# A change to a kernel

A Trainium2 kernel in raw Bass. Each change is traced through the code before it is run; then its result is given, and at the end why.

## The inputs

From the reference program:

~~~python
D_MODEL = 1024
BATCH = 1
SEQ = 128
DEPTH = 2
DEC_BATCH = 1
DEC_SEQ = 512
PAST_LEN = 128
GRID_W = 64
POS_BASE = 10000.0
EPS = 1e-6
A_HEADS = 4
A_DK = 128
A_DV = 128
A_DIM = A_HEADS * A_DV
SHORT_CONV = 7
CHUNK = 64
B_CH = D_MODEL // 2
B_CONV = 31
MIX_WIDTH = A_DIM + B_CH
P_AB = 4 * A_DIM + 4 * A_HEADS + 2 * B_CH
C_GROUPS = 8
PEER_HEADS = 8
PEER_KEYS = 128
PEER_N = PEER_KEYS * PEER_KEYS
PEER_DK = 128
PEER_TOPK = 16
PEER_BLOCK = 128
kernel_name = 'hybrid_deltanet_conformer_fnet_peer_diffusion_step'
F32 = jnp.float32
_drawn_inputs = setup_inputs
def setup_inputs(seed: int = 0) -> dict:
    key = jax.random.key(seed)
    ks = jax.random.split(key, 32)
    ne = (DEPTH + 1) // 2
    no = DEPTH // 2
    nrm = lambda i, shape, scale: jax.random.normal(ks[i], shape, F32) * scale
    dt = jnp.exp(jax.random.uniform(ks[12], (ne, 2, A_HEADS), F32, math.log(1e-3), math.log(0.1)))
    return {
        'x_prompt': nrm(0, (BATCH, SEQ, D_MODEL), 1.0),
        'x_sample': nrm(1, (DEC_BATCH, DEC_SEQ, D_MODEL), 1.0),
        'state_delta': nrm(2, (DEC_BATCH, ne, 2, A_HEADS, A_DK, A_DV), 0.1),
        'c': nrm(3, (DEC_BATCH, D_MODEL), 1.0),
        'c_ctx': nrm(4, (D_MODEL,), 1.0),
        'ada_w': nrm(5, (DEPTH, D_MODEL, 6 * D_MODEL), 0.5 * D_MODEL ** -0.5),
        'ada_b': nrm(6, (DEPTH, 6 * D_MODEL), 0.02),
        'norm1_g': 1.0 + nrm(7, (DEPTH, D_MODEL), 0.02),
        'norm2_g': 1.0 + nrm(8, (DEPTH, D_MODEL), 0.02),
        'w_in_ab': nrm(9, (ne, D_MODEL, P_AB), D_MODEL ** -0.5),
        'conv_qkv_w': nrm(10, (ne, SHORT_CONV, 3 * A_DIM), SHORT_CONV ** -0.5),
        'a_log': jnp.log(jax.random.uniform(ks[11], (ne, 2, A_HEADS), F32, 1.0, 16.0)),
        'dt_bias': dt + jnp.log(-jnp.expm1(-dt)),
        'delta_norm_g': 1.0 + nrm(13, (ne, A_DV), 0.02),
        'conf_dw_w': nrm(14, (ne, B_CONV, B_CH), B_CONV ** -0.5),
        'conf_dw_b': nrm(15, (ne, B_CH), 0.02),
        'conf_ln_g': 1.0 + nrm(16, (ne, B_CH), 0.02),
        'conf_ln_b': nrm(17, (ne, B_CH), 0.02),
        'w_out_ab': nrm(18, (ne, MIX_WIDTH, D_MODEL), MIX_WIDTH ** -0.5),
        'w_out_c': nrm(19, (no, D_MODEL, D_MODEL), D_MODEL ** -0.5),
        'peer_wq': nrm(20, (DEPTH, D_MODEL, PEER_HEADS * 2 * PEER_DK), D_MODEL ** -0.5),
        'peer_k1': nrm(21, (DEPTH, PEER_HEADS, PEER_KEYS, PEER_DK), PEER_DK ** -0.5),
        'peer_k2': nrm(22, (DEPTH, PEER_HEADS, PEER_KEYS, PEER_DK), PEER_DK ** -0.5),
        'peer_u': nrm(23, (DEPTH, PEER_N, D_MODEL), D_MODEL ** -0.5),
        'peer_v': nrm(24, (DEPTH, PEER_N, D_MODEL), 0.5),
        'final_norm_g': 1.0 + nrm(25, (D_MODEL,), 0.02),
    }
def setup_inputs(seed=0):
    import zlib
    import numpy as np
    out = dict(_drawn_inputs(seed))
    spreads = {}
    factors = {'state_delta': 5.589,
     'norm2_g': 19.276,
     'delta_norm_g': 75.809,
     'conf_dw_b': 5.543,
     'conf_ln_g': 74.504,
     'conf_ln_b': 75.687,
     'final_norm_g': 23.697}
    for name, (base, spread) in spreads.items():
        noise = np.random.default_rng([zlib.crc32(name.encode()), seed]).standard_normal(out[name].shape)
        drawn = base * np.exp(spread * noise) if base else spread * noise
        out[name] = jnp.asarray(drawn.astype(out[name].dtype))
    for name, factor in factors.items():
        out[name] = (out[name] * factor).astype(out[name].dtype)
    return out
~~~

## The kernel

This version passes the check below. Parts that the changes do not touch are left out, as marked.

~~~python
from contextlib import ExitStack
import numpy as np
import concourse.bass as bass
from concourse import mybir
F32 = mybir.dt.float32
F32R = mybir.dt.float32r
U32 = mybir.dt.uint32
ALU = mybir.AluOpType
ACT = mybir.ActivationFunctionType
AX = mybir.AxisListType
P = 128
D = 1024
NC = D // P
S_CTX, S_DEC = 128, 512
T = S_CTX + S_DEC
TILES = T // P
# ... lines 17 to 21 left out
HEADS = 4
# ... lines 23 to 53 left out
    def wait(self, n=None):
# ... lines 55 to 62 left out
    def wait(self, n=None):
# ... lines 64 to 69 left out
def load_stage(nc, m, d):
    sm = Sems(nc, "load")
    loaded, added = sm("loaded"), sm("added")
    with nc.sbuf_tensor("pos", [P, NC, S_DEC], F32) as pos:
        with nc.Block() as block:
            @block.sync
            def _(sp):
                for dst, src in ((m["xT"], d["xT"]), (m["mats"], d["mats"]), (m["gains"], d["gains"]),
                                 (pos, d["pos"])):
                    sp.dma_start(dst[:], src).then_inc(loaded, 16)
# ... lines 80 to 91 left out
class Modulation:
# ... lines 93 to 117 left out
    def turn(self, pe):
        k = 2 * self.count
        pe.wait_ge(self.rows_ready, 1)
        for b in range(SLAB // P):
            mm = self.nc.tensor.transpose(self.mod_ps[:, b, :], self.rows[0:k, b * P:(b + 1) * P], self.m["mats"][0:k, IDENT, 0:k])
        mm.then_inc(self.turned, 1)
    def finish(self, dve):
# ... lines 125 to 128 left out
        st.link(self.nc.vector.tensor_tensor(
            m["mod"][:, l].rearrange("p a c k -> p (a c) k")[:, cols].rearrange("p (n b) k -> p b n k", b=b),
            self.mod_ps[:].rearrange("p b (n k) -> p b n k", k=2),
            m["adab"][:, l, cols].rearrange("p (n b) -> p b n", b=b).unsqueeze(3).to_broadcast([P, b, self.count, 2]), ALU.add))
        parts = range(self.first * SLAB // D, (self.first + self.count) * SLAB // D)
        for n in range(2):
            if 1 + 3 * n in parts:
                st.link(self.nc.vector.scalar_tensor_tensor(
                    out=m["amul"][:, l, n], in0=m["mod"][:, l, 1 + 3 * n], scalar=1.0,
                    in1=m["gains"][:, 2 * l + n, :].unsqueeze(2).to_broadcast([P, NC, 2]), op0=ALU.add, op1=ALU.mult))
def ada_stage(nc, m, d):
    sm = Sems(nc, "ada")
# ... lines 141 to 172 left out
def norm_stage(nc, m, tag, mul, add, out):
    sm = Sems(nc, tag)
# ... lines 175 to 178 left out
    with nc.sbuf_tensor(tag + "sq", [P, 2, T], F32) as sq, nc.sbuf_tensor(tag + "var", [P, T], F32) as var, \
# ... lines 180 to 182 left out
        with nc.Block() as block:
# ... lines 184 to 199 left out
            def _(dve):
                st = Steps(dve, steps)
                dve.wait_ge(sq_used, NC)
                for (a, b), ps in zip(SEGS, (ssA, ssB)):
                    nc.vector.tensor_scalar(var[:, a:b], ps[:, 0:b - a], 1.0 / D, EPS, ALU.mult, ALU.add).then_inc(var_ready, 1)
                dve.wait_ge(std_ready, 1)
                st.link(nc.vector.reciprocal(var[:], rstd[:]))
                for c in range(NC):
                    st.link(nc.vector.tensor_tensor(xn[:, c % 2, :], xT[:, c, :], var[:], ALU.mult))
                    if c >= 2:
                        dve.wait_ge(h_used, (16 if final else 1) * (c - 1))
                    for k, (a, b) in enumerate(SEGS):
                        nc.vector.tensor_scalar(h[:, c % 2, a:b], xn[:, c % 2, a:b], mul(c, k), add(c, k),
                                                ALU.mult, ALU.add if add(c, k) is not None else ALU.bypass).then_inc(h_ready, 1)
# ... lines 214 to 255 left out
    sm = Sems(nc, tag)
# ... lines 257 to 326 left out
def copy_out(nc, dst, first=0):
    def evacuate(n, j, ps):
        return nc.scalar.copy(halves(dst[:, bass.ds(n + first, 1), :].rearrange("p o t -> p (o t)")), ps[:, :, 0:HALF])
    return evacuate
def add_to_x(nc, m, gate):
    def evacuate(n, j, ps):
        for half, a, b, k in PIECES:
            x = m["xT"][:, bass.ds(n, 1), a:b].rearrange("p o t -> p (o t)")
            g = gate[:, bass.ds(n, 1), k:k + 1].rearrange("p o t -> p (o t)")
            last = nc.vector.scalar_tensor_tensor(out=x, in0=ps[:, half, a - half * HALF:b - half * HALF], scalar=g, in1=x,
                                                  op0=ALU.mult, op1=ALU.add)
# ... lines 338 to 345 left out
def experts_in_stage(nc, m, tag, d, l, hi, lo, q_dram, a_dram, g_dram):
    sm = Sems(nc, tag)
# ... lines 348 to 351 left out
        sm(x) for x in ("keys_full", "q_full", "scored", "s_taken", "steps", "exp_ready", "exp_done", "ready", "turned",
                        "t_taken", "g_stored"))
    USES = TILE_BLOCKS // 2
    REST = P - TILES * TILE_BLOCKS
    with ExitStack() as es:
        sb = lambda n, shape, dt=F32: es.enter_context(nc.sbuf_tensor(tag + n, shape, dt))
# ... lines 358 to 376 left out
        bank = [es.enter_context(nc.psum_tensor(f"{tag}bank{k}", [P, QUAD, P], F32)) for k in range(4)]
        ident, iota = m["mats"][:, IDENT, :], m["mats"][:, IOTA, :]
# ... lines 379 to 382 left out
        def _(sp):
# ... lines 384 to 390 left out
            with sp.Fori(0, TILES) as t:
# ... lines 392 to 397 left out
            for b in range(REST):
                load(TILES, b)
        @block.tensor
        def _(pe):
# ... lines 402 to 414 left out
            with pe.Fori(0, TILES) as t:
                for b in range(TILE_BLOCKS):
# ... lines 417 to 426 left out
                    if b == 12:
                        pe.wait_ge(ready, t + 2)
                        for w, src in enumerate((rows[:, 0, :], rows[:, 1, :], gate[:].rearrange("p h k -> p (h k)"))):
                            mm = nc.tensor.transpose(bank[2][:, w, :], src, ident)
                        mm.then_inc(turned, 1)
            for b in range(REST):
                products(TILES, b)
        @block.scalar
        def _(act):
# ... lines 436 to 449 left out
            with act.Fori(0, TILES) as t:
                for b in range(TILE_BLOCKS):
# ... lines 452 to 464 left out
                    if b == 9:
                        act.wait_ge(exp_ready, t + 1)
                        nc.scalar.activation(ex[:], ex[:], ACT.Exp).then_inc(exp_done, 1)
# ... lines 468 to 477 left out
            for b in range(REST):
                if b + 1 < REST:
                    split_hi(TILES, b + 1)
                take(TILES, b)
            for j in range(2):
                act.wait_ge(stored[j], 16 * (P // 2 + 1))
            act.wait_ge(g_stored, (16 * STORES) * (TILES + 1))
        @block.vector
        def _(dve):
# ... lines 487 to 491 left out
            def one_hots(t, q):
                j, n, t0 = q % 2, q // 2, q * QUAD
                dve.wait_ge(made[j], t * (NQ // 2) + (n + 1))
                v.tensor_tensor(oh1[:, j], iota.unsqueeze(1).to_broadcast([P, QUAD, P]),
                                tops[:, 0, t0:t0 + QUAD].unsqueeze(2).to_broadcast([P, QUAD, P]), ALU.is_equal).then_inc(one1[j], 1)
                for k in range(QUAD):
                    last = v.tensor_scalar(oh2[:, j, k, :], iota, tops[:, 1, t0 + k:t0 + k + 1], tops[:, 2, t0 + k:t0 + k + 1],
                                           ALU.is_equal, ALU.mult)
                last.then_inc(one2[j], 1)
            split_lo(0, 0)
            with dve.Fori(0, TILES) as t:
# ... lines 503 to 521 left out
                def choose(w):
                    st.link(v.tensor_tensor(eq, pickf[:, w, :].unsqueeze(2).to_broadcast([P, P, TOPK]),
                                            iota[:, 0:TOPK].unsqueeze(1).to_broadcast([P, P, TOPK]), ALU.is_equal))
                    eq4 = eq.rearrange("p (h k) a -> p h k a", h=PEER_HEADS)
                    st.link(v.tensor_tensor(eq4, eq4, idxf[:, w:NSC:2, :].unsqueeze(2).to_broadcast([P, PEER_HEADS, TOPK, TOPK]), ALU.mult))
                    if w == 0:
                        dve.wait_ge(turned, t + 1)
                    st.link(v.tensor_reduce(rows[:, w, :], eq, AX.X, ALU.add))
                for b in range(TILE_BLOCKS):
# ... lines 531 to 540 left out
                    if b == 5:
                        st.wait()
                        st.done(v.tensor_copy(idxf[:], idx[:]))
                        v1 = val[:, 0:NSC:2, :].unsqueeze(3).to_broadcast([P, PEER_HEADS, TOPK, TOPK])
                        v2 = val[:, 1:NSC:2, :].unsqueeze(2).to_broadcast([P, PEER_HEADS, TOPK, TOPK])
# ... lines 546 to 549 left out
                    if b == 9:
                        st.wait()
                        v.tensor_tensor(ex[:], sv[:], sv[:, :, 0:1].to_broadcast([P, PEER_HEADS, TOPK]), ALU.subtract).then_inc(exp_ready, 1)
# ... lines 553 to 558 left out
                    if b == 11:
                        dve.wait_ge(exp_done, t + 1)
                        st.link(v.tensor_reduce(den[:], ex[:], AX.X, ALU.add))
                        st.link(v.reciprocal(rden[:], den[:]))
                        v.tensor_tensor(gate[:], ex[:], rden[:].unsqueeze(2).to_broadcast([P, PEER_HEADS, TOPK]), ALU.mult).then_inc(ready, 1)
# ... lines 564 to 566 left out
            for b in range(1, REST):
                split_lo(TILES, b)
    sm.close()
def experts_out_stage(nc, m, tag, v_dram, g_dram, a_dram, gate):
    sm = Sems(nc, tag)
# ... lines 572 to 577 left out
    with ExitStack() as es:
        sb = lambda n, shape, dt=F32: es.enter_context(nc.sbuf_tensor(tag + n, shape, dt))
# ... lines 580 to 589 left out
        def _(sp):
            credit(sp, v_split + w_ready + w_split + evac_done + chunk_done[0] + chunk_done[1])
            with sp.Fori(0, N_IT) as i:
                for s in range(2 * GRP):
# ... lines 594 to 597 left out
                    for k, src in enumerate((g_dram, a_dram)):
                        sp.dma_start(ga[:, r, k], src[bass.ds(i * 2 * GRP + s, 1)].rearrange("o p n -> p (o n)")).then_inc(g_full[r], 16)
# ... lines 600 to 617 left out
        def _(dve):
            def prepare(i, s):
# ... lines 620 to 622 left out
                nc.vector.tensor_tensor(w[:, r, :], ga[:, r, 0, :], ga[:, r, 1, :], ALU.mult).then_inc(w_ready[r], 1)
                dve.wait_ge(w_hi[r], u + 1)
                nc.vector.tensor_tensor(wlo[:, s, :], w[:, r, :], whi[:, s, :].bitcast(F32), ALU.subtract).then_inc(w_split[r], 1)
            def evacuate(i, grp, c):
# ... lines 627 to 629 left out
                for half, a, b, k in PIECES:
                    x = m["xT"][:, c, a:b]
                    last = nc.vector.scalar_tensor_tensor(out=x, in0=psums[j][:, half, a - half * HALF:b - half * HALF],
                                                          scalar=gate[:, c, k:k + 1], in1=x, op0=ALU.mult, op1=ALU.add)
# ... lines 634 to 670 left out
IDENT, IOTA, INCL, NMATS = 0, 1, 2, 4
STRICT, LEVEL = 0, 2
NMASKS = LEVEL + 2 * LEVELS
def constants():
    r, c = np.arange(P)[:, None], np.arange(P)[None, :]
    mats = [r == c, np.broadcast_to(c, (P, P)), r <= c, r >= c, r < c, r > c]
    for level in range(LEVELS):
# ... lines 678 to 680 left out
        mats += [lower, lower.T]
    mats = np.stack(mats, 1).astype(np.float32)
    return np.ascontiguousarray(mats[:, :NMATS]), np.ascontiguousarray(mats[:, NMATS:])
def col_a(t):
    return t if t < S_CTX else t + PAD_A
def decay_stage(nc, m, d, hi, lo, lg, beta, gcol):
    sm = Sems(nc, "decay")
    full, wsplit, rows_made, rows_taken, made, steps, act_steps, summed = (
        sm(x) for x in ("full", "wsplit", "rows_made", "rows_taken", "made", "steps", "act_steps", "summed"))
    K = 4 * HEADS
    with nc.sbuf_tensor("wab", [P, NC, 16], F32) as wab, nc.sbuf_tensor("wabhi", [P, NC, 16], F32R) as wabhi, \
            nc.sbuf_tensor("wablo", [P, NC, 16], F32R) as wablo, nc.sbuf_tensor("alog", [P, 2, 8], F32) as alog, \
            nc.sbuf_tensor("alpha", [P, TILES, 8], F32) as alpha, nc.sbuf_tensor("abuf", [P, 3, TILES, 8], F32) as abuf, \
            nc.sbuf_tensor("abrows", [P, T], F32) as rows, nc.psum_tensor("abT", [P, 2, 512], F32) as abT, \
            nc.psum_tensor("abps", [P, TILES, 16], F32) as abps, nc.psum_tensor("gps", [P, TILES, 8], F32) as gps:
        with nc.Block() as block:
# ... lines 697 to 701 left out
            def _(pe):
# ... lines 703 to 710 left out
                for t in range(TILES):
                    mm = nc.tensor.transpose(abps[:, t, :], rows[0:K, t * P:(t + 1) * P], m["mats"][0:K, IDENT, 0:K])
                mm.then_inc(made, 1)
                pe.wait_ge(steps, 5)
                for dr in range(2):
                    for t in range(TILES):
                        mm = nc.tensor.matmul(gps[:, t, dr * 4:dr * 4 + 4], m["mats"][:, INCL + dr, :], lg[:, t, dr * 4:dr * 4 + 4],
# ... lines 718 to 720 left out
            def _(act):
# ... lines 722 to 728 left out
                st.link(nc.scalar.activation(abuf[:, 0], abuf[:, 0], ACT.Exp, scale=-1.0))
                st.done(nc.scalar.activation(abuf[:, 1], abuf[:, 0], ACT.Ln, bias=1.0))
                st.done(nc.scalar.activation(abuf[:, 2, 0, :], alog[:, 0, :], ACT.Exp))
                st.done(nc.scalar.activation(beta[:], abps[:, :, 8:16], ACT.Sigmoid))
                st.wait()
            @block.vector
            def _(dve):
# ... lines 736 to 739 left out
                st.link(nc.vector.tensor_tensor(alpha[:], abps[:, :, 0:8], alog[:, 1:2, :].to_broadcast([P, TILES, 8]), ALU.add))
# ... lines 741 to 744 left out
                st.link(nc.vector.tensor_tensor(alpha[:], alpha[:], abuf[:, 2, 0:1, :].to_broadcast([P, TILES, 8]), ALU.mult))
                st.link(nc.vector.tensor_scalar(lg[:], alpha[:], -1.0, None, ALU.mult))
# ... lines 747 to 749 left out
class ShortConvolution:
    def __init__(self, nc, sm, d, src, dst, w):
        self.nc, self.d, self.src, self.dst, self.w = nc, d, src, dst, w
# ... lines 753 to 755 left out
    def start(self, dve):
        for a, e in ((0, PAD_A), (PAD_A + S_CTX, 2 * PAD_A + S_CTX), (LEN_A - PAD_A, LEN_A)):
            self.nc.vector.memset(self.src[:, :, a:e], 0.0).then_inc(self.padded, 1)
        dve.wait_ge(self.padded, 3)
        dve.wait_ge(self.full, 16)
    def step(self, dve, i, j):
        v, n = self.nc.vector, LEN_A - TAPS_A + 1
        half = (TAPS_A + 1) // 2
        for tap in range(j * half, min((j + 1) * half, TAPS_A)):
            if tap:
                hold(dve, self.conv, i * (2 * TAPS_A) + 2 * tap)
            for e in range(2):
                b = bass.ds(i * 2 + e, 1)
                flat = lambda ap: ap.rearrange("p o t -> p (o t)")
                x, wt, out = flat(self.src[:, b, tap:tap + n]), flat(self.w[:, b, tap:tap + 1]), flat(self.dst[:, b, :])
                if tap == 0:
                    ins = v.tensor_scalar(out, x, wt, None, ALU.mult)
                else:
                    ins = v.scalar_tensor_tensor(out=out, in0=x, scalar=wt, in1=out, op0=ALU.mult, op1=ALU.add)
# ... lines 775 to 777 left out
def qkv_norm_stage(nc, m, d, dst, z_in, z):
    sm = Sems(nc, "conv")
# ... lines 780 to 782 left out
        sm(x) for x in ("sq_ready", "sq_used", "var_ready", "std_ready", "inv_ready", "normed", "silued"))
    with nc.sbuf_tensor("csq", [P, 2, N], F32) as sq, \
# ... lines 785 to 790 left out
        with nc.Block() as block:
# ... lines 792 to 795 left out
            def _(dve):
                for b in range(2 * HEADS):
# ... lines 798 to 802 left out
                    for (a0, a1), ps in zip(SEGS, psums[j]):
                        nc.vector.tensor_scalar(var[:, j, a0:a1], ps[:, 0:a1 - a0], f, f * EPS, ALU.mult, ALU.add).then_inc(var_ready, 1)
# ... lines 805 to 807 left out
                    for a0, a1 in SEGS:
                        x = dst[:, b, col_a(a0):col_a(a0) + a1 - a0]
                        nc.vector.tensor_tensor(x, x, var[:, j, a0:a1], ALU.mult).then_inc(normed, 1)
# ... lines 811 to 818 left out
            def _(act):
                for b in range(NB):
                    nc.scalar.activation(dst[:, b, :], dst[:, b, :], ACT.Silu).then_inc(silued, 1)
                nc.scalar.activation(z[:], z_in, ACT.Silu).then_inc(silued, 1)
                for b in range(2 * HEADS):
# ... lines 824 to 826 left out
                    nc.scalar.activation(sq[:, b % 2, :], dst[:, b, :], ACT.Square).then_inc(sq_ready, 1)
# ... lines 828 to 845 left out
def conformer_stage(nc, m, d, conf, hi, lo, first):
    sm = Sems(nc, "conf")
# ... lines 848 to 850 left out
        sm(x) for x in ("full", "sig", "conv", "sq_ready", "sq_used", "steps", "act_steps", "sum_done", "centred",
                        "var_done", "scaled", "split"))
    with nc.sbuf_tensor("hh", [P, NB, LEN_B], F32) as hh, nc.sbuf_tensor("acc", [P, NB, N], F32) as acc, \
# ... lines 854 to 860 left out
        with nc.Block() as block:
# ... lines 862 to 900 left out
                                              start=b == 0, stop=b == NB - 1)
                    mm.then_inc(sq_used, 1)
            @block.vector
            def _(dve):
                st = Steps(dve, steps)
                v = nc.vector
                zeros = ((0, PAD_B), (PAD_B + S_CTX, 2 * PAD_B + S_CTX), (LEN_B - PAD_B, LEN_B))
                for a, e in zeros:
                    v.memset(hh[:, :, a:e], 0.0).then_inc(conv, 1)
                v.memset(rstd[:], 1.0).then_inc(conv, 1)
                dve.wait_ge(sig, NB)
                for b in range(NB):
                    for k, (a, e) in enumerate(SEGS):
                        c0 = a + PAD_B * (k + 1)
                        v.tensor_tensor(hh[:, b, c0:c0 + e - a], conf[:, b, a:e], conf[:, NB + b, a:e], ALU.mult).then_inc(conv, 1)
                dve.wait_ge(full, 16)
                base = 4 + 2 * NB
                dve.wait_ge(conv, base)
                for tap in range(TAPS_B):
                    for b in range(NB):
                        x, wt = hh[:, b, tap:tap + N], w[:, b, tap:tap + 1]
                        if tap == 0:
                            ins = v.tensor_scalar(acc[:, b, :], x, wt, w[:, b, TAPS_B:TAPS_B + 1], ALU.mult, ALU.add)
                        else:
                            dve.wait_ge(conv, base + (tap - 1) * NB + b + 1)
                            ins = v.scalar_tensor_tensor(out=acc[:, b, :], in0=x, scalar=wt, in1=acc[:, b, :], op0=ALU.mult, op1=ALU.add)
                        ins.then_inc(conv, 1)
                dve.wait_ge(conv, base + TAPS_B * NB)
                dve.wait_ge(sum_done, 1)
                for c0, a, e in cols:
                    st.done(v.tensor_scalar(mean[:, c0:c0 + e - a], (bA if a == 0 else bB)[:, 0:e - a], 1.0 / B_CH, None, ALU.mult))
                st.done(v.memset(mean[:, S_CTX:S_CTX + PAD_B], 0.0))
                st.wait()
                for b in range(NB):
                    v.tensor_tensor(acc[:, b, :], acc[:, b, :], mean[:], ALU.subtract).then_inc(centred, 1)
                dve.wait_ge(centred, NB)
                dve.wait_ge(sq_used, NB)
                for c0, a, e in cols:
                    v.tensor_scalar(rstd[:, c0:c0 + e - a], (bA if a == 0 else bB)[:, 0:e - a], 1.0 / B_CH, EPS,
                                    ALU.mult, ALU.add).then_inc(var_done, 1)
                dve.wait_ge(act_steps, 1)
                st.link(v.reciprocal(rstd[:], mean[:]))
                for b in range(NB):
                    st.done(v.tensor_tensor(acc[:, b, :], acc[:, b, :], rstd[:], ALU.mult))
                st.wait()
                for b in range(NB):
                    v.tensor_scalar(acc[:, b, :], acc[:, b, :], w[:, b, TAPS_B + 1:TAPS_B + 2], w[:, b, TAPS_B + 2:TAPS_B + 3],
                                    ALU.mult, ALU.add).then_inc(scaled, 1)
                for b in range(NB):
                    dve.wait_ge(split, b + 1)
                    st.done(v.tensor_tensor(lo[:, first + b, :], out[:, b, :], hi[:, first + b, :].bitcast(F32), ALU.subtract))
                st.wait()
                mod.finish(dve)
    sm.close()
def tokens_stage(nc, m, qkv, tok):
    sm = Sems(nc, "tok")
    made, taken = ([sm(f"{x}{j}") for j in range(2)] for x in ("made", "taken"))
    with nc.psum_tensor("tA", [P, HEADS, P], F32) as tA, nc.psum_tensor("tB", [P, HEADS, P], F32) as tB:
        work = [(w, t) for w in range(2) for t in range(TILES)]
        with nc.Block() as block:
            @block.tensor
            def _(pe):
                for n, (w, t) in enumerate(work):
                    if n >= 2:
                        pe.wait_ge(taken[n % 2], n // 2)
                    c0 = col_a(t * P)
                    for h in range(HEADS):
                        mm = nc.tensor.transpose((tA, tB)[n % 2][:, h, :], qkv[:, (w + 1) * HEADS + h, c0:c0 + P], m["mats"][:, IDENT, :])
                    mm.then_inc(made[n % 2], 1)
            @block.scalar
            def _(act):
                for n, (w, t) in enumerate(work):
                    act.wait_ge(made[n % 2], n // 2 + 1)
                    nc.scalar.copy(tok[:, w, t], (tA, tB)[n % 2][:]).then_inc(taken[n % 2], 1)
                for j in range(2):
                    act.wait_ge(taken[j], len(work) // 2)
    sm.close()
def delta_stage(nc, m, d, qkv, tok, lg, beta, gcol, o_acc, state_out):
    sm = Sems(nc, "delta")
    names = ("full", "zeroed", "wide", "gsum", "prod", "diff", "gcopy", "exped", "decayed", "nmat", "ptmat", "scaled",
# ... lines 981 to 987 stand in the diff
        lgb, betab = sb("lgb", [P, DH, P]), sb("betab", [P, DH, P])
# ... lines 989 to 995 stand in the diff
        banks = [es.enter_context(nc.psum_tensor(f"dl_ps{k}", [P, DH, P], F32)) for k in range(4)]
        gbc, bbc, kk, kq = banks
        ident = m["mats"][:, IDENT, :]
        mats = m["mats"]
        block = es.enter_context(nc.Block())
        units = [((t, TILES - t) if t else (0, 0), 1 if t else 0) for t in range(TILES)]
        heads = lambda dr: slice(dr * HEADS, (dr + 1) * HEADS)
        both_dh = lambda dr: range(dr * HEADS, (dr + 1) * HEADS)
        cols = lambda t: slice(col_a(t * P), col_a(t * P) + P)
        def xz_count(n, level, dr):
            return 4 * (n * (LEVELS + 1) + level) + (2 * (dr + 1) if level else 4)
        @block.sync
        def _(sp):
            sp.dma_start(masks[:], d["masks"]).then_inc(masked_in, 16)
            sp.dma_start(states[1][:], d["state"]).then_inc(full, 16)
            sp.wait_ge(s_new, DH)
            sp.dma_start(state_out.rearrange("k d v -> d k v"), states[0][:]).then_inc(st_out, 16)
            sp.wait_ge(st_out, 16)
        @block.tensor
        def _(pe):
            for n, (tiles, k) in enumerate(units):
# ... lines 1017 to 1029 stand in the diff
                    nc.tensor.matmul(kk[:, dh, :], kT, kT, start=True, stop=True)
                    mm = nc.tensor.matmul(kq[:, dh, :], kT, qkv[:, h, cols(t)], start=True, stop=True)
                mm.then_inc(prod, 1)
                pe.wait_ge(nmat, 4 * (n + 1))
                for level in range(LEVELS):
                    a = n * LEVELS + level
                    for dr in range(2):
                        pe.wait_ge(xz, xz_count(n, level, dr))
                        for dh in both_dh(dr):
                            mm = nc.tensor.matmul(gbc[:, dh, :], nm[:, dh, :], Z[:, dh, :], start=True, stop=True)
                        mm.then_inc(qt_mm, 1)
                    for dr in range(2):
                        pe.wait_ge(qt_done, 2 * a + dr + 1)
                        for dh in both_dh(dr):
                            mm = nc.tensor.matmul(bbc[:, dh, :], Qt[:, dh, :], X[:, dh, :], start=True, stop=True)
                            if level < LEVELS - 1:
                                mm = nc.tensor.matmul(kk[:, dh, :], X[:, dh, :], Qt[:, dh, :], start=True, stop=True)
                        mm.then_inc(xz_mm, 1)
                pe.wait_ge(scaled, 8 * (n + 1))
                pe.wait_ge(ptmat, n + 1)
                for dr in range(2):
                    pe.wait_ge(xz, xz_count(n, LEVELS, dr))
                    for dh in both_dh(dr):
                        mm = nc.tensor.matmul(kq[:, dh, :], kb[:, dh, :], X[:, dh, :], start=True, stop=True)
                    mm.then_inc(w_mm, 1)
                if n == 0:
                    pe.wait_ge(zeroed, 1)
                if n == 1:
                    pe.wait_ge(full, 16)
                for dr in range(2):
                    pe.wait_ge(wneg_done, 2 * n + dr + 1)
                    for dh in both_dh(dr):
                        nc.tensor.matmul(gbc[:, dh, :], X[:, dh, :], vb[:, dh, :], start=True, stop=False)
                        mm = nc.tensor.matmul(gbc[:, dh, :], wneg[:, dh, :], S[:, dh, :], start=False, stop=True)
                    mm.then_inc(u_mm, 1)
                for dr in range(2):
                    pe.wait_ge(u_done, 2 * n + dr + 1)
                    for dh in both_dh(dr):
                        nc.tensor.matmul(bbc[:, dh, :], S[:, dh, :], qdec[:, dh, :], start=True, stop=False)
                        mm = nc.tensor.matmul(bbc[:, dh, :], u[:, dh, :], pt[:, dh, :], start=False, stop=True)
                    mm.then_inc(o_mm, 1)
                for dr in range(2):
                    for dh in both_dh(dr):
                        mm = nc.tensor.matmul(kk[:, dh, :], kdec[:, dh, :], u[:, dh, :], start=True, stop=True)
                    mm.then_inc(s_mm, 1)
        @block.scalar
        def _(act):
            for n in range(TILES):
# ... lines 1078 to 1090 stand in the diff
                for dr in range(2):
                    act.wait_ge(u_mm, 2 * n + dr + 1)
                    nc.scalar.copy(u[:, heads(dr), :], gbc[:, heads(dr), :]).then_inc(u_done, 1)
        @block.gpsimd
        def _(pool):
            for n, (tiles, _) in enumerate(units):
                pool.wait_ge(small, n + 1)
                if n:
                    pool.wait_ge(s_mm, 2 * n)
                for dr in range(2):
                    t, hs = tiles[dr], heads(dr)
                    per = lambda x: x.unsqueeze(2).to_broadcast([P, HEADS, P])
                    nc.gpsimd.tensor_tensor(kb[:, hs, :], tok[:, 0, t], per(beg[:, hs]), ALU.mult).then_inc(scaled, 1)
                    nc.gpsimd.tensor_tensor(vb[:, hs, :], tok[:, 1, t], per(beta[:, t, hs]), ALU.mult).then_inc(scaled, 1)
                    nc.gpsimd.tensor_tensor(kdec[:, hs, :], tok[:, 0, t], per(kd[:, hs]), ALU.mult).then_inc(scaled, 1)
                    nc.gpsimd.tensor_tensor(qdec[:, hs, :], qkv[:, 0:HEADS, cols(t)], egbc[:, hs, :], ALU.mult).then_inc(scaled, 1)
# ... lines 1107 to 1124 stand in the diff
                    v.tensor_scalar(dt_[:, dh, :], gbc[:, dh, :], gcol[:, t, dh:dh + 1], 0.0, ALU.subtract, ALU.min).then_inc(diff, 1)
                v.tensor_copy(gl[:, 0:HEADS], gbc[:, 0:HEADS, P - 1]).then_inc(decayed, 1)
                v.tensor_copy(gl[:, HEADS:DH], gbc[:, HEADS:DH, 0]).then_inc(decayed, 1)
                for dr in range(2):
                    v.tensor_copy(eg[:, heads(dr)], gcol[:, tiles[dr], heads(dr)]).then_inc(decayed, 1)
                dve.wait_ge(decayed, 5 * n + 4)
                if n:
# ... lines 1132 to 1153 stand in the diff
                        hs = heads(dr)
                        dve.wait_ge(qt_mm, 2 * a + dr + 1)
                        mask = masks[:, LEVEL + 2 * level + dr, :].unsqueeze(1).to_broadcast([P, HEADS, P])
                        v.tensor_tensor(Qt[:, hs, :], gbc[:, hs, :], mask, ALU.mult).then_inc(qt_done, 1)
                    for dr in range(2):
                        hs = heads(dr)
                        dve.wait_ge(xz_mm, 2 * a + dr + 1)
                        dve.wait_ge(xz, xz_count(n, level, dr))
# ... lines 1162 to 1167 stand in the diff
                        dve.wait_ge(o_add, 1)
                    o = o_acc[:, :, tiles[dr] * P:(tiles[dr] + 1) * P]
                    v.tensor_tensor(o, o, bbc[:, heads(dr), :], ALU.add).then_inc(o_add, 1)
                if n == 1:
                    dve.wait_ge(full, 16)
                for dh in range(DH):
                    dve.wait_ge(s_mm, 2 * n + dh // HEADS + 1)
                    v.scalar_tensor_tensor(out=S[:, dh, :], in0=S[:, dh, :], scalar=egl[:, dh:dh + 1], in1=kk[:, dh, :],
                                           op0=ALU.mult, op1=ALU.add).then_inc(s_new, 1)
                dve.wait_ge(s_new, DH * (n + 1))
                dve.wait_ge(o_add, 2 * (n + 1))
    sm.close()
def gated_norm_stage(nc, m, o_acc, z, hi, lo):
    sm = Sems(nc, "onorm")
    sq_ready, made, var_ready, std_ready, steps, out_ready, hi_ready, root_used = (
        sm(x) for x in ("sq_ready", "made", "var_ready", "std_ready", "steps", "out_ready", "hi_ready", "root_used"))
    with nc.sbuf_tensor("osq", [P, HEADS, T], F32) as sq, nc.sbuf_tensor("ovar", [P, HEADS, T], F32) as var, \
            nc.psum_tensor("oA", [P, 512], F32) as oA, nc.psum_tensor("oB", [P, 512], F32) as oB:
        with nc.Block() as block:
            @block.scalar
            def _(act):
                for h in range(HEADS):
                    nc.scalar.activation(sq[:, h, :], o_acc[:, h, :], ACT.Square).then_inc(sq_ready, 1)
                act.wait_ge(var_ready, 2 * HEADS)
                nc.scalar.activation(sq[:], var[:], ACT.Sqrt).then_inc(std_ready, 1)
                for h in range(HEADS):
                    act.wait_ge(out_ready, h + 1)
                    nc.scalar.copy(hi[:, h, :], o_acc[:, h, :]).then_inc(hi_ready, 1)
            @block.tensor
            def _(pe):
                for h in range(HEADS):
                    pe.wait_ge(sq_ready, h + 1)
                    if h:
                        pe.wait_ge(var_ready, 2 * h)
                    for (a, b), ps in zip(SEGS, (oA, oB)):
                        mm = nc.tensor.matmul(ps[:, 0:b - a], m["ones"][:], sq[:, h, a:b], start=True, stop=True)
                    mm.then_inc(made, 1)
            @block.vector
            def _(dve):
                st = Steps(dve, steps)
                v = nc.vector
                for h in range(HEADS):
                    dve.wait_ge(made, h + 1)
                    for (a, b), ps in zip(SEGS, (oA, oB)):
                        v.tensor_scalar(var[:, h, a:b], ps[:, 0:b - a], 1.0 / DK, EPS, ALU.mult, ALU.add).then_inc(var_ready, 1)
                dve.wait_ge(std_ready, 1)
                st.link(v.reciprocal(var[:], sq[:]))
                st.link(v.scalar_tensor_tensor(out=o_acc[:], in0=o_acc[:], scalar=m["gains"][:, NORM_A, 0:1], in1=var[:],
                                               op0=ALU.mult, op1=ALU.mult))
                for h in range(HEADS):
                    v.tensor_tensor(o_acc[:, h, :], o_acc[:, h, :], z[:, h, :], ALU.mult).then_inc(out_ready, 1)
                for h in range(HEADS):
                    dve.wait_ge(hi_ready, h + 1)
                    st.done(v.tensor_tensor(lo[:, h, :], o_acc[:, h, :], hi[:, h, :].bitcast(F32), ALU.subtract))
                st.wait()
    sm.close()
def fourier_stage(nc, m, d, hi, lo, out_hi, out_lo):
    sm = Sems(nc, "dft")
    full, dhi, dlo, one_mm, one_hi, one_lo, two_mm, two_hi, two_lo, two_out = (
        sm(x) for x in ("full", "dhi", "dlo", "one_mm", "one_hi", "one_lo", "two_mm", "two_hi", "two_lo", "two_out"))
    NCHAN, NCTX, NSEQ = 2 * P, 2 * P, 8 * S_DEC
    NALL = NCHAN + NCTX + NSEQ
    with ExitStack() as es:
        sb = lambda n, shape, dt=F32: es.enter_context(nc.sbuf_tensor("ft_" + n, shape, dt))
        dft, dfthi, dftlo = sb("dft", [P, NALL]), sb("dfthi", [P, NALL], F32R), sb("dftlo", [P, NALL], F32R)
        f1, f1hi, f1lo = sb("f1", [P, TILES, NCHAN]), sb("f1hi", [P, TILES, NCHAN], F32R), sb("f1lo", [P, TILES, NCHAN], F32R)
        f2 = sb("f2", [P, T])
        ps1 = [es.enter_context(nc.psum_tensor(f"ft_a{k}", [P, 2, NCHAN], F32)) for k in range(3)]
        psA = es.enter_context(nc.psum_tensor("ft_pa", [P, 128], F32))
        psB = es.enter_context(nc.psum_tensor("ft_pb", [P, 512], F32))
        block = es.enter_context(nc.Block())
        triple = lambda a, al, b, bl: ((a, b), (a, bl), (al, b))
        @block.sync
        def _(sp):
            sp.dma_start(dft[:], d["dft"]).then_inc(full, 16)
        @block.scalar
        def _(act):
            act.wait_ge(full, 16)
            nc.scalar.copy(dfthi[:], dft[:]).then_inc(dhi, 1)
            for g in range(NC):
# ... lines 1248 to 1250 left out
                for t in range(TILES):
# ... lines 1252 to 1274 left out
        def _(pe):
            pe.wait_ge(dlo, 1)
            def channels(g):
                if g:
                    pe.wait_ge(one_hi, 6 * g - 1)
                for t in range(TILES):
# ... lines 1281 to 1285 left out
            for g in range(NC):
# ... lines 1287 to 1289 left out
                for k, ps in enumerate((psA, psB)):
                    tiles = range(1) if k == 0 else range(1, TILES)
                    prods = [(t, part, x, y) for t in tiles for part in range(2) for x, y in triple(f1hi, f1lo, dfthi, dftlo)]
# ... lines 1293 to 1304 left out
def build(nc, d, out, stop=None):
    with ExitStack() as top:
        sb = lambda es, n, shape, dt=F32: es.enter_context(nc.sbuf_tensor(n, shape, dt))
        m = {
            "xT": sb(top, "xT", [P, NC, T]),
            "mats": sb(top, "mats", [P, NMATS, P]),
# ... lines 1311 to 1344 left out
def even_mixer(nc, m, d, hi, lo, state_out):
    with ExitStack() as es:
        sb = lambda e, n, shape, dt=F32: e.enter_context(nc.sbuf_tensor(n, shape, dt))
        qkv = sb(es, "qkv", [P, 3 * HEADS, LEN_A - TAPS_A + 1])
        z = sb(es, "z", [P, HEADS, T])
        lg, beta, gcol = (sb(es, n, [P, TILES, 2 * HEADS]) for n in ("lg", "beta", "gcol"))
        with ExitStack() as inner:
# ... lines 1352 to 1366 left out
            decay_stage(nc, m, d, hi, lo, lg, beta, gcol)
            qkv_norm_stage(nc, m, d, qkv, zc[:, 0:HEADS, :], z)
            conformer_stage(nc, m, d, conf, hi, lo, HEADS)
        with ExitStack() as inner:
            tok = sb(inner, "tok", [P, 2, TILES, HEADS, P])
            o_acc = sb(inner, "o_acc", [P, HEADS, T])
            tokens_stage(nc, m, qkv, tok)
            delta_stage(nc, m, d, qkv, tok, lg, beta, gcol, o_acc, state_out)
# ... lines 1375 to 1406 left out
def layout(x_prompt, x_sample, state_delta, c, c_ctx, ada_w, ada_b, norm1_g, norm2_g, w_in_ab, conv_qkv_w, a_log, dt_bias,
# ... lines 1408 to 1420 left out
    return {
        "xT": chunked(np.concatenate([g(x_prompt)[0], g(x_sample)[0]], 0).T),
        "pos": position_embedding(),
        "mats": constants()[0],
        "masks": constants()[1],
# ... lines 1426 to 1457 left out
~~~

## The check

Each version is built for the chip and then run in the instruction-level simulator with its race detector on. The run must end, and the outputs must be finite and agree with the reference within bounds. A version can fail by a data race, a semaphore race, a deadlock, NaN or inf, wrong values, a read of memory that it has not written, or a refusal by the build. The simulator fills memory that was never written with NaN and refuses most reads of bytes that still belong to an earlier tile. The race detector takes semaphore waits and drains, with what follows from them, as order. Queue order serves between TensorE's matmuls and transposes, except in the row-tile case below; on another engine it does not order a compute instruction's write after an earlier compute instruction's read, whatever the distance. It also counts as data races, when nothing orders them, two engines on one PSUM bank and 32-partition quadrant, reads included; two matmuls from different row tiles of one tiling mode into one bank and quadrant; and two Pool instructions in which different Q7 cores both read or both write the same 16 partitions, the cores being counted from each operand's start partition. A wait on an engine's compute instruction covers its earlier compute instructions. Most reads of SBUF or PSUM bytes last written under another tensor's name are refused, padding included.

## Change 1, to the kernel above

~~~diff
--- before.py
+++ after.py
@@ -981,7 +981,7 @@
              "staged", "qt_mm", "qt", "xz_mm", "xz", "w_mm", "wneg", "u_mm", "u", "o_mm", "o_add", "s_mm", "s_new", "st_out", "small")
     full, zeroed, wide, gsum, prod, diff, gcopy, exped, decayed, nmat, ptmat, scaled, staged, qt_mm, qt_done, xz_mm, xz, w_mm, \
         wneg_done, u_mm, u_done, o_mm, o_add, s_mm, s_new, st_out, small = (sm(x) for x in names)
-    masked_in = sm("masked_in")
+    masked_in, causal = sm("masked_in"), sm("causal")
     DH = 2 * HEADS
     with ExitStack() as es:
         sb = lambda n, shape, dt=F32: es.enter_context(nc.sbuf_tensor("dl_" + n, shape, dt))
@@ -989,7 +989,7 @@
         egbc, dt_, nm, pt = sb("egbc", [P, DH, P]), sb("dt", [P, DH, P]), sb("nm", [P, DH, P]), sb("pt", [P, DH, P])
         X, Z, Qt = sb("X", [P, DH, P]), sb("Z", [P, DH, P]), sb("Qt", [P, DH, P])
         kb, vb, kdec, qdec = sb("kb", [P, DH, P]), sb("vb", [P, DH, P]), sb("kdec", [P, DH, P]), sb("qdec", [P, DH, P])
-        wneg, u = lgb, betab
+        wneg, u = dt_, egbc
         states = (sb("sctx", [P, DH, P]), sb("sdec", [P, DH, P]))
         gl, kd, eg, egl, beg = (sb(n, [P, DH]) for n in ("gl", "kd", "eg", "egl", "beg"))
         masks = sb("masks", [P, NMASKS, P])
@@ -1017,13 +1017,16 @@
                 S = states[k]
                 pe.wait_ge(wide, 4 * (n + 1))
                 if n:
-                    pe.wait_ge(o_add, 2 * n)
-                    pe.wait_ge(s_new, DH * n)
                     pe.wait_ge(u_done, 2 * n)
                 for dh in range(DH):
-                    nc.tensor.matmul(gbc[:, dh, :], lgb[:, dh, :], mats[:, INCL + dh // HEADS, :], start=True, stop=True)
-                    mm = nc.tensor.matmul(bbc[:, dh, :], betab[:, dh, :], ident, start=True, stop=True)
+                    mm = nc.tensor.matmul(gbc[:, dh, :], lgb[:, dh, :], mats[:, INCL + dh // HEADS, :], start=True, stop=True)
                 mm.then_inc(gsum, 1)
+                if n:
+                    pe.wait_ge(o_add, 2 * n)
+                for dh in range(DH):
+                    nc.tensor.matmul(bbc[:, dh, :], betab[:, dh, :], ident, start=True, stop=True)
+                if n:
+                    pe.wait_ge(s_new, DH * n)
                 for dh in range(DH):
                     h, t = dh % HEADS, tiles[dh // HEADS]
                     kT = qkv[:, HEADS + h, cols(t)]
@@ -1078,13 +1081,15 @@
                 act.wait_ge(gsum, n + 1)
                 if n:
                     act.wait_ge(o_mm, 2 * n)
+                act.wait_ge(diff, DH * (n + 1))
+                nc.scalar.activation(dt_[:], dt_[:], ACT.Exp).then_inc(exped, 1)
                 act.wait_ge(decayed, 5 * n + 2)
+                if n:
+                    act.wait_ge(s_mm, 2 * n)
                 nc.scalar.activation(egbc[:], gbc[:], ACT.Exp).then_inc(exped, 1)
                 act.wait_ge(gcopy, 3 * (n + 1))
                 for x in (kd, eg, egl):
                     nc.scalar.activation(x[:], x[:], ACT.Exp).then_inc(exped, 1)
-                act.wait_ge(diff, DH * (n + 1))
-                nc.scalar.activation(dt_[:], dt_[:], ACT.Exp).then_inc(exped, 1)
                 for dr in range(2):
                     act.wait_ge(w_mm, 2 * n + dr + 1)
                     nc.scalar.mul(wneg[:, heads(dr), :], kq[:, heads(dr), :], -1.0).then_inc(wneg_done, 1)
@@ -1107,18 +1112,18 @@
         @block.vector
         def _(dve):
             v = nc.vector
+            def widen(tiles):
+                for dr in range(2):
+                    t, hs = tiles[dr], heads(dr)
+                    for dst, src in ((lgb, lg), (betab, beta)):
+                        v.tensor_copy(dst[:, hs, :], src[:, t, hs].unsqueeze(2).to_broadcast([P, HEADS, P])).then_inc(wide, 1)
+            widen(units[0][0])
             v.memset(states[0][:], 0.0).then_inc(zeroed, 1)
             v.memset(o_acc[:], 0.0).then_inc(zeroed, 1)
             dve.wait_ge(zeroed, 2)
             dve.wait_ge(masked_in, 16)
             for n, (tiles, k) in enumerate(units):
                 S = states[k]
-                for dr in range(2):
-                    t, hs = tiles[dr], heads(dr)
-                    for dst, src in ((lgb, lg), (betab, beta)):
-                        v.tensor_copy(dst[:, hs, :], src[:, t, hs].unsqueeze(2).to_broadcast([P, HEADS, P])).then_inc(wide, 1)
-                for x in (X, Z):
-                    v.tensor_copy(x[:], ident.unsqueeze(1).to_broadcast([P, DH, P])).then_inc(xz, 2)
                 dve.wait_ge(gsum, n + 1)
                 for dh in range(DH):
                     t = tiles[dh // HEADS]
@@ -1132,22 +1137,25 @@
                     dve.wait_ge(scaled, 8 * n)
                 v.tensor_tensor(kd[:], gl[:], eg[:], ALU.subtract).then_inc(gcopy, 1)
                 v.tensor_copy(egl[:], gl[:]).then_inc(gcopy, 2)
+                for x in (X, Z):
+                    v.tensor_copy(x[:], ident.unsqueeze(1).to_broadcast([P, DH, P])).then_inc(xz, 2)
+                by_dir = lambda x: x[:].rearrange("p (r h) t -> p r h t", r=2)
+                both = lambda a, mats=masks: mats[:, a:a + 2, :].unsqueeze(2).to_broadcast([P, 2, HEADS, P])
+                dve.wait_ge(prod, n + 1)
+                v.tensor_tensor(by_dir(nm), by_dir(kk), both(STRICT), ALU.mult).then_inc(nmat, 1)
+                dve.wait_ge(nmat, 4 * n + 1)
+                v.tensor_tensor(nm[:], nm[:], bbc[:], ALU.mult).then_inc(nmat, 1)
+                dve.wait_ge(nmat, 4 * n + 2)
+                dve.wait_ge(exped, 5 * n + 1)
+                v.tensor_tensor(nm[:], nm[:], dt_[:], ALU.mult).then_inc(nmat, 2)
                 dve.wait_ge(exped, 5 * (n + 1))
                 for dr in range(2):
                     v.tensor_tensor(beg[:, heads(dr)], eg[:, heads(dr)], beta[:, tiles[dr], heads(dr)], ALU.mult).then_inc(
                         *((small, 1) if dr else (decayed, 1)))
-                masked = dt_[:].rearrange("p (r h) t -> p r h t", r=2)
-                both = lambda a, mats=masks: mats[:, a:a + 2, :].unsqueeze(2).to_broadcast([P, 2, HEADS, P])
-                v.tensor_tensor(masked, masked, both(INCL, m["mats"]), ALU.mult).then_inc(nmat, 1)
-                dve.wait_ge(nmat, 4 * n + 1)
-                dve.wait_ge(prod, n + 1)
+                dve.wait_ge(nmat, 4 * n + 4)
+                v.tensor_tensor(by_dir(dt_), by_dir(dt_), both(INCL, m["mats"]), ALU.mult).then_inc(causal, 1)
+                dve.wait_ge(causal, n + 1)
                 v.tensor_tensor(pt[:], dt_[:], kq[:], ALU.mult).then_inc(ptmat, 1)
-                dve.wait_ge(ptmat, n + 1)
-                v.tensor_tensor(dt_[:], dt_[:], kk[:], ALU.mult).then_inc(nmat, 1)
-                dve.wait_ge(nmat, 4 * n + 2)
-                v.tensor_tensor(masked, masked, both(STRICT), ALU.mult).then_inc(nmat, 1)
-                dve.wait_ge(nmat, 4 * n + 3)
-                v.tensor_tensor(nm[:], dt_[:], bbc[:], ALU.mult).then_inc(nmat, 1)
                 for level in range(LEVELS):
                     a = n * LEVELS + level
                     for dr in range(2):
@@ -1162,6 +1170,8 @@
                         v.tensor_tensor(X[:, hs, :], X[:, hs, :], bbc[:, hs, :], ALU.subtract).then_inc(xz, 1 if level < LEVELS - 1 else 2)
                         if level < LEVELS - 1:
                             v.tensor_tensor(Z[:, hs, :], Z[:, hs, :], kk[:, hs, :], ALU.subtract).then_inc(xz, 1)
+                if n + 1 < TILES:
+                    widen(units[n + 1][0])
                 for dr in range(2):
                     dve.wait_ge(o_mm, 2 * n + dr + 1)
                     if n == 0 and dr:
~~~

### Trace

1. The diff, hunk by hunk.
 - `masked_in, causal`: one new semaphore, `causal`.
 - `wneg, u = dt_, egbc`: aliases move from `lgb`, `betab` to `dt_`, `egbc`.
 - PE: the `gbc` matmuls are split from the `bbc` ones. `gsum` now sits on the last `gbc` matmul, `o_add` is awaited before `bbc`, and `s_new` before `kk`/`kq`.
 - ACT: Exp of `dt_` moves first (after `diff`), and an `s_mm` wait precedes Exp of `gbc` into `egbc`.
 - DVE: `widen` is called before the loop and at the end of a unit. The `X`, `Z` copies move after `egl`.
 - DVE: `nm` is built from `kk`, `bbc`, `dt_`, and `nmat` gets 1+1+2. `beg` follows, then `causal` and `ptmat`.
 - DVE: `widen(units[n + 1][0])` runs after the levels if `n + 1 < TILES`.

2. Counts of `wide`. The initial call gives 4, and PE in unit 0 needs `4 * (n + 1)` = 4. The end of unit 0 gives 8, which unit 1 needs. TILES is 5, so the last call is at n = 3 (20), needed at n = 4. Is `lgb` or `betab` overwritten while PE reads it? DVE has passed `prod` n+1, and that increment is on a PE matmul after both readers. The counts meet and the overwrite is ordered.

3. Alias `wneg = dt_`. ACT writes it after `w_mm` 2n+dr+1. PE passes `ptmat` n+1 before `w_mm`, and `ptmat` is on the last DVE read of `dt_`, after `nm * dt_` and the causal product. In the next unit DVE writes `dt_` after `gsum` n+2. That matmul follows the `wneg` matmuls of unit n on PE, whose matmuls complete in order per the Trainium skill's TensorE page. Both edges are present.

4. Alias `u = egbc`. ACT writes `u` after `u_mm`. Pool reads `egbc` for `qdec`, and PE waits `scaled` 8(n+1) before `w_mm`, so that read is over. The next Exp into `egbc` waits `s_mm` 2n, which covers the `o_mm` and `s_mm` matmuls reading `u`. At n = 1 it waits 2, the two increments of unit 0. Ordered.

5. PE start of unit 1. `gbc` is overwritten after `u_done` 2, so ACT's copy out of `gbc` is finished. `bbc` waits `o_add` 2, the two DVE additions of unit 0. `kk` waits `s_new` 8, the eight state updates. `kq` was last read by ACT for `wneg`, and PE passed `wneg_done` 2 in unit 0. `gbc` has 8·128·4 = 4096 bytes per partition, two whole banks, and so have the other three. No tensor shares a bank with another, so the earlier start of `gbc` beside DVE reads of `bbc` and `kk` is no bank conflict.

6. Can waits form a cycle? In unit 1 ACT waits `s_mm` 2 before `egbc`. PE reaches `s_mm` in unit 0 after `u_done` 2, which ACT gave earlier. DVE waits `exped` 5n+1 before the third `nm` product; ACT needs only `gsum`, `o_mm` and `diff` for it, all issued before. `causal` n+1 is incremented just above its wait. No cycle appears.

7. `nm` operands. `by_dir(kk)` is [P, 2, 4, 128] from PSUM, the mask is an SBUF broadcast, and the output is SBUF: one PSUM input. The product with `bbc` also has one. `kk` and `bbc` are written before `prod` n+1. The old readers of `nm` are PE matmuls before `gsum`. In-place steps wait `nmat` 4n+1 and 4n+2, then 4n+4 after the increment by 2. Legal and ordered.

8. `X`, `Z`. The copies add 2+2 to `xz`, giving 4 in unit 0, as `xz_count(0, 0, dr)` = 4 asks. PE readers of the previous unit are covered by `gsum`. The later place loses nothing here.

9. What did the old position of `nmat` carry? Formerly every `nmat` increment came after `dve.wait_ge(exped, 5 * (n + 1))`, so PE's `pe.wait_ge(nmat, 4 * (n + 1))` implied all five ACT Exps had ended, the read of `gbc` among them. Now the last `nmat` increment (by 2) follows only `dve.wait_ge(exped, 5 * n + 1)`.

10. Unit 0 by hand. ACT: `gsum` 1, `diff` 8, Exp of `dt_` brings `exped` to 1; then `decayed` 2 and `nc.scalar.activation(egbc[:], gbc[:], ACT.Exp)` brings it to 2. DVE: `gl` copies, `kd`, `egl`, `X`, `Z` (`xz` 4), `prod` 1, `nm` products 1 and 2, wait `exped` 1, third product, `nmat` 4. PE: `nmat` 4, `xz` 4, then `nc.tensor.matmul(gbc[:, dh, :], nm[:, dh, :], Z[:, dh, :], ...)`. Does anything put the ACT read of `gbc` before this write?

11. Candidate edges. `exped` 1 belongs to the instruction in front of the `egbc` Exp, so it covers only that one. `prod` and `gsum` come from PE. `xz` comes from DVE copies that await no ACT instruction after the Exp of `dt_`. `exped` 5 is awaited by DVE after the last `nmat` increment, and PE learns of it at the earliest through `qt_done`, behind the first `gbc` write. No edge exists. ACT may still be reading `gbc` while PE overwrites it: same bytes, same two banks. The Trainium skill's PSUM page says that such a TensorE write against a ScalarE read in one bank and quadrant is a collision the hardware does not arbitrate.

12. A middle unit, n = 2: PE waits `nmat` 12, given after `exped` 11, while the `egbc` Exp is `exped` 12. The last, n = 4: `nmat` 20 after `exped` 21, with the Exp at 22. The gap repeats in every unit. The DVE reads of `gbc` are ordered, since they precede `nmat` on its queue and `decayed` 5n+2 holds ACT back from them.

13. Remaining: `eg` is rewritten next unit after DVE passed `causal`, covering `beg`. `kd` waits `scaled` 8n.

14. Weighing. The aliases, the early `widen` and the split PE start are all closed by waits. The one open pair is ACT's read of `gbc` against PE's level 0 write, first present in unit 0 and missing an order on every schedule. A detector working from waits should report it there, before any value is compared. The forecast is a data race.

Verdict before the run: it fails with a data race (chance of passing: 4 in 100).

### Result

The version failed with a data race.

~~~text
PsumBankConflict: PSUM bank conflict (core 0): PE WRITE(dl_ps0) and the earlier Activation READ(dl_ps0) both use PSUM bank 0, partitions 0-31, and nothing orders them: the earlier instruction is Activation instruction #162 and engine PE is only synchronized with Activation instructions through #161.
Prior Instruction I-3593 : ACT Activation wait:S[delta_decayed]>=2 out=[dt.float32@dl_egbc_set:[[1024, 128], [1, 1024]]] in=[dt.float32@dl_ps0_set:[[1024, 128], [1, 1024]], 0, 1, 0] func=ActivationFunctionType.Exp  update:S[delta_exped]++1
Current Instruction I-2218 :  PE Matmult wait:S[delta_xz]>=4 out=[dt.float32@dl_ps0_set:[[1024, 128], [1, 128]]] in=[dt.float32@dl_Z_set:[[1024, 128], [1, 128]], dt.float32@dl_nm_set:[[1024, 128], [1, 128]]] start_tensor_calc=True stop_tensor_calc=True tile_size=(128, 128) tile_position=(0, 0) 
~~~

## Trying a fix

Step 11 found this pair. Activation #162 is the Exp out of `gbc` (`dl_ps0`), raising `delta_exped` to 2; PE's level 0 matmul knows Activation only through #161, the `exped` 1 instruction. PE itself must wait for `exped` 5n+2, leaving DVE's earlier third `nm` product unchanged.

~~~diff
--- before.py
+++ after.py
@@ -1035,4 +1035,5 @@
                 mm.then_inc(prod, 1)
                 pe.wait_ge(nmat, 4 * (n + 1))
+                pe.wait_ge(exped, 5 * n + 2)
                 for level in range(LEVELS):
                     a = n * LEVELS + level
~~~

The new wait counts the Exp that reads `gbc`, so every level write follows it. That Exp needs only `gsum`, `diff`, `decayed` and older `o_mm` and `s_mm`, all reachable before level 0, so no cycle arises. Later `exped` increments come from ACT after the counted ones. Values and space stay unchanged. The remaining risk is a second fault hidden behind this one among the aliases or the early `widen`; their printed waits appear complete. Chance of passing: 92 in 100.

The patched version passed the check.

The pass confirms that the missing order was ACT's read of `gbc` before PE's level 0 write; the patched version was not run on a chip. The patch cures the fault with no extra order. It gives up only the overlap of level 0 with the `egbc` Exp. Raising DVE's `exped` wait from 5n+1 to 5n+2 would also serve, but would hold back the third `nm` product too.

## Why change 1 failed

The deciding rule is that a TensorE write and a ScalarE read of one PSUM bank and quadrant need an order. It comes from the check and from the Trainium skill's PSUM page. By that page, overlap on a chip raises `PSUM_COLLISION` and corrupts reads; here the same bytes are overwritten too. Before the change, `dve.wait_ge(exped, 5 * (n + 1))` stood ahead of each `nmat` increment and carried that order to PE.

The trace in hindsight. The forecast was right. Steps 9 to 11 decided it and hold: `nmat` no longer carried the ACT read, and the level 0 matmul is the write that meets it. The message confirms the pair, the unit and the gap of one instruction. The recount of step 12 holds: 11 against 12 for n = 2, and 21 against 22 for n = 4. The patched version adds only one PE wait. Its pass therefore settles, for the checker, the aliases of steps 3 and 4, the early `widen` of step 2, the split PE start of step 5 and the cycle question of step 6.

To carry over. When a consumer's wait on one engine's count is lowered, or moved behind an increment on which a third engine waits, list every access which the old count also covered through that consumer. Check that each later access which conflicts with one of them still has an order after it. In PSUM, any two engines on one bank and quadrant conflict, reads included.
